# A change to a kernel

A Trainium2 kernel in raw Bass. Each change is traced through the code before it is run; then its result is given, and at the end why.

## The inputs

From the reference program:

~~~python
D_MODEL = 2048
BATCH = 1
SEQ = 256
DEPTH = 1
DEC_BATCH = 1
DEC_SEQ = 32
PAST_LEN = 256
CHUNK = 64
D_SSM = D_MODEL // 2
SSM_GROUP = 16
N_SSM_GROUPS = D_SSM // SSM_GROUP
SSM_STATE = 64
DT_MIN = 0.001
DT_MAX = 0.1
D_CONV = D_MODEL // 2
CONV_WIDTH = 31
CONV_BUF = CONV_WIDTH - 1
N_EXP_GROUPS = 4
EXP_PER_GROUP = 8
N_EXPERTS = N_EXP_GROUPS * EXP_PER_GROUP
TOP_K_INNER = 2
D_EXPERT = D_MODEL // 8
EPS = 1e-6
IN_COLS = D_SSM + 2 * D_CONV + 2 * D_MODEL
kernel_name = "hybrid_s5_conformer_hmoe_stream_step"
~~~

The reference program's inputs, by name, type and shape:

~~~text
x_prompt: float32 [1, 256, 2048]
x_sample: float32 [1, 32, 2048]
state_ssm_re: float32 [1, 1, 64, 64]
state_ssm_im: float32 [1, 1, 64, 64]
cache_conv: float32 [1, 1, 30, 1024]
norm_mix_g: float32 [1, 2048]
w_in: float32 [1, 2048, 7168]
lam_re: float32 [1, 64, 64]
lam_im: float32 [1, 64, 64]
log_dt: float32 [1, 64]
b_re: float32 [1, 64, 64, 16]
b_im: float32 [1, 64, 64, 16]
c_re: float32 [1, 64, 16, 64]
c_im: float32 [1, 64, 16, 64]
d_skip: float32 [1, 64, 16]
w_ssm_glu: float32 [1, 1024, 4096]
conv_w: float32 [1, 31, 1024]
conv_b: float32 [1, 1024]
conv_ln_g: float32 [1, 1024]
conv_ln_b: float32 [1, 1024]
w_conv_out: float32 [1, 1024, 2048]
w_out: float32 [1, 2048, 2048]
norm_ffn_g: float32 [1, 2048]
w_router_group: float32 [1, 2048, 4]
b_router_group: float32 [1, 4]
w_router_expert: float32 [1, 2048, 32]
b_router_expert: float32 [1, 32]
w_exp_gate: float32 [1, 32, 2048, 256]
w_exp_up: float32 [1, 32, 2048, 256]
w_exp_down: float32 [1, 32, 256, 2048]
norm_final_g: float32 [2048]
~~~

## The kernel

This version passes the check below. Parts that the changes do not touch are left out, as marked.

~~~python
import math
from contextlib import ExitStack
import concourse.bass as bass
from concourse import mybir
from concourse.alu_op_type import AluOpType as ALU
F32 = mybir.dt.float32
I32 = mybir.dt.int32
ACT = mybir.ActivationFunctionType
AX = mybir.AxisListType.X
P = 128
D = 2048
KD = D // P
DC = 1024
KC = DC // P
TP, TS = 256, 32
N = TP + TS
TOK, NT = 96, N // 96
G, PS, HC = 64, 64, 16
PAIRS = G // 2
QP = 4
TAPS = 31
PAD = TAPS - 1
VW = PAD + TP + PAD + TS
CW = VW - PAD
SMP = PAD + TP
EXPERTS, EG, EPG, FE = 32, 4, 8, 256
SLOTS = 2 * N
ST = -(-SLOTS // P)
NARROW, WIDE = 64, N
XW_COLS = 800
assert SLOTS - (NARROW + 1) + WIDE <= XW_COLS
DOWN_N = 96
EPS = 1e-6
ROUND = 12582912.0
TWO_PI_1 = 6.28125
TWO_PI_2 = float(int((2 * math.pi - TWO_PI_1) * 2 ** 20) / 2 ** 20)
TWO_PI_3 = 2 * math.pi - TWO_PI_1 - TWO_PI_2
SLOT = 4096
class Slots:
    def __init__(self):
        self.fills = [0, 0, 0]
    def use(self, slot):
        self.fills[slot] += 1
        return self.fills[slot] - 1
    def loop(self, plan, turns):
        first = [self.fills[s] for s in plan]
        for s in plan:
            self.fills[s] += turns
        assert len(set(plan)) == len(plan)
        return first
class Chain:
    def __init__(self, eng, sem):
        self.eng, self.sem, self.n, self.turn = eng, sem, 0, 0
    def __call__(self, ins):
        self.n += 1
        ins.then_inc(self.sem, 1)
        self.eng.wait_ge(self.sem, self.turn + self.n)
    def enter(self, i, per_turn):
        self.turn, self.start, self.per_turn = i * per_turn, self.n, per_turn
    def leave(self, turns):
        assert self.n - self.start == self.per_turn, self.n - self.start
        self.n = self.start + turns * self.per_turn
        self.turn = 0
def build(nc, i_, o_, xt_dram, h_dram, slots_dram):
    ctx = ExitStack()
    with ctx:
        arena = ctx.enter_context(nc.sbuf_tensor("arena", [P, 53000], F32))
        pb = ctx.enter_context(nc.psum_tensor("pb", [P, 8, 512], F32))
        made = {}
        def sem(name):
            if name not in made:
                made[name] = ctx.enter_context(nc.semaphore(name))
            return made[name]
        def at(off, *shape, rows=P):
            size = math.prod(shape)
            v = arena[0:rows, off:off + size]
            if len(shape) == 2:
                v = v.rearrange("p (a b) -> p a b", b=shape[1])
            if len(shape) == 3:
                v = v.rearrange("p (a b c) -> p a b c", b=shape[1], c=shape[2])
            return v
        RING = [s * SLOT for s in range(3)]
        IDENT, ONES, CV, TRI = 12288, 12416, 12544, 13016
        WR, RB = 13112, 13688
        FO = 13828
        S1F = 14340
        IDX = 14352
        CNTI, OFFI = 14364, 14396
        MAG, INJ = 14428, 14460
        FIN = 14524
        PAR = 14652
        REV = 14660
        XN, SG, UT, VP, ALLW = 14888, 19496, 28712, 31016, 33800
        XRI, E, DEC, W, T = 37896, 40200, 42504, 43656, 45960
        ACC, UCUR, BCUR, CCUR = 47112, 47430, 47718, 47974
        ACC2 = 52326
        EL, SBT = 48230, 50278
        PT = 50278
        XNAT = 37896
        XT = SG
        ROWS, LD, BR, CR, CACHE = 44400, 44912, 44928, 45952, 46976
        SPA = 37896
        BBP, CPAD = 40200, 42248
        VOUT = SG + 4608
        YB, MU = 33800, 36104
        SBT2, SQ, MT, HT = 37896, 39048, 42504, 48392
        HROWS = 30824
        XNT, OH, TMP, LGT, XG, Y = 46856, 27688, 29416, 30400, 30824, 14888
        XW, IOT, HIDT, HID, RT = 43624, 44424, 44648, 44840, 45800
        GW_T = 14358
        HN, GF, YG = 46856, 27688, 14888
# ... lines 112 to 114 left out
        c_lr, c_li, c_dt, c_sr, c_si, c_cw = 64, 96, 128, 160, 192, 224
        xn, xt, ht = at(XN, KD, N), at(XT, KD, N), at(HT, KD, N)
        sg, ut, vp = at(SG, 2 * KD, N), at(UT, KC, N), at(VP, KC, VW)
        mt = at(MT, KD, N)
        ring = [at(r, SLOT) for r in RING]
        block = ctx.enter_context(nc.Block())
        w_in = i_["w_in"][0]
        def cols(w, c0, width):
            return w[:, bass.ds(c0, width)].rearrange("(k p) c -> p k c", p=P)
        def slot_view(s, width):
            return ring[s].rearrange("p (k c) -> p k c", c=width)
        U_PLAN = [0, 1, 2, 0]
        V_PLAN, G_PLAN, GLU_PLAN, CO_PLAN, WO_PLAN, EXP_PLAN = [2, 1], [0, 1], [2, 0], [1, 2], [0, 1], [2, 0, 1]
# ... lines 128 to 131 left out
        glu_fill = plan.loop(GLU_PLAN, 4)
        co_fill = plan.loop(CO_PLAN, 2)
        wo_fill = plan.loop(WO_PLAN, 4)
        exp_fill = plan.loop(EXP_PLAN, EXPERTS)
        FIRST = {
# ... lines 137 to 141 left out
        def first_slot(eng, e, wide):
            return eng.value_load(at(OFFI, EXPERTS, rows=1).bitcast(I32)[0:1, bass.ds(e, 1)], min_val=0,
                                  max_val=SLOTS - (NARROW + 1) if wide else SLOTS)
        @block.sync
        def _(sp):
            slots = Slots()
            def load(s, fill, src, width):
                sp.wait_ge(sem(f"block_done{s}"), fill)
                sp.dma_start(slot_view(s, width), src).then_inc(sem(f"slot_full{s}"), 16)
# ... lines 151 to 169 left out
                load(1, f[1] + i, cols(w_in, i * 512 + 3 * DC + 256, 256), 256)
            glu = i_["w_ssm_glu"][0]
            f = slots.loop([2, 0], 4)
            with sp.Fori(0, 4) as i:
                load(2, f[0] + i, cols(glu, i * 512, 512), 512)
                load(0, f[1] + i, cols(glu, i * 512 + D, 512), 512)
            sp.dma_start(at(HT, KD * N), xt_dram).then_inc(sem("ht_in"), 16)
            wco = i_["w_conv_out"][0]
            f = slots.loop([1, 2], 2)
            with sp.Fori(0, 2) as i:
                load(1, f[0] + i, cols(wco, i * 1024, 512), 512)
                load(2, f[1] + i, cols(wco, i * 1024 + 512, 512), 512)
            wo = i_["w_out"][0]
            f = slots.loop([0, 1], 4)
            with sp.Fori(0, 4) as i:
                load(0, f[0] + i, cols(wo, i * 512, 256), 256)
                load(1, f[1] + i, cols(wo, i * 512 + 256, 256), 256)
            gate, up, down = i_["w_exp_gate"][0], i_["w_exp_up"][0], i_["w_exp_down"][0]
            f = slots.loop([2, 0, 1], EXPERTS)
            sp.wait_ge(sem("block_done1"), exp_fill[2])
# ... lines 190 to 197 left out
            for s in range(ST):
                n = min(P, SLOTS - s * P)
                sp.wait_ge(sem("row_act"), 2 * (s + 1))
                sp.wait_ge(sem("row_dve"), 2 * (s + 1))
                sp.dma_start(slots_dram[s * P:s * P + n, :], arena[0:n, s * D:(s + 1) * D]).then_inc(sem("slots_out"), 16)
            o = at(YG, NT, 2, D, rows=TOK)
            for j in range(NT):
                sp.wait_ge(sem("y_done"), j + 1)
# ... lines 206 to 212 left out
        def _(po):
# ... lines 214 to 239 left out
            with po.Fori(0, KC) as i:
# ... lines 241 to 243 left out
                po.wait_ge(sem("rot_done"), 1 + i)
# ... lines 245 to 257 left out
                mag = at(MAG, PAIRS)[:, bass.ds(i * QP, QP)].unsqueeze(2)
                po.tensor_copy(dec[:, :, 1:TP], mag.to_broadcast([P, QP, TP - 1])).then_inc(sem("tab_ready"), 1)
                po.tensor_copy(dec[:, :, TP + 1:N], mag.to_broadcast([P, QP, TS - 1])).then_inc(sem("tab_ready"), 1)
            chain.leave(KC)
            po.wait_ge(sem("block_done1"), wo_fill[1] + 4)
            po.iota(at(IOT, SLOTS, rows=TOK).bitcast(I32), pattern=[[1, SLOTS]], base=0,
                    channel_multiplier=0).then_inc(sem("iota_done"), 1)
            xg = at(XG, KD, XW_COLS)
# ... lines 266 to 268 left out
            def window(e):
                off = po.value_load(at(OFFI, EXPERTS, rows=1).bitcast(I32)[0:1, bass.ds(e, 1)],
                                    min_val=0, max_val=SLOTS)
                po.wait_ge(sem("block_done0"), exp_fill[1] + e)
                po.tensor_copy(at(XW, KD, NARROW), xg[:, :, bass.ds(off, NARROW)]).then_inc(sem("xw_ready"), 1)
# ... lines 274 to 279 left out
            po.wait_ge(sem("slots_out"), 16 * ST)
# ... lines 281 to 289 left out
        def _(pe):
# ... lines 291 to 293 left out
            def mm(out, lhsT, rhs, first, last):
                return pe.matmul(out, lhsT, rhs, start=first, stop=last)
            def products(s, fill, kt, width, rhs, outs, each=None):
                pe.wait_ge(sem(f"slot_full{s}"), (fill + 1) * 16)
                w = slot_view(s, width)
                for c, out in enumerate(outs):
                    for k in range(kt):
                        last = mm(out, w[:, k, c * P:(c + 1) * P], rhs[:, k, :], k == 0, k == kt - 1)
                last.then_inc(sem(f"block_done{s}"), 1)
                return last
            pe.wait_ge(sem("consts"), 5)
            pe.wait_ge(sem("x_in"), 64)
            nat = arena[0:TOK, XNAT:XNAT + NT * D].rearrange(
                "p (j k c) -> p j k c", j=NT, c=P)
            for m in range(KD // 2):
                b = 2 * (m % 2)
                if m >= 2:
                    pe.wait_ge(sem("xt_act" if m % 2 == 0 else "xt_dve"), m // 2)
                for kk in range(2):
                    for j in range(NT):
# ... lines 314 to 316 left out
            def column_sums(src, bank, kt, width, ready, out, per_wait=1):
                for k in range(kt):
                    if k % per_wait == 0:
                        pe.wait_ge(ready[0], ready[1] + k // per_wait + 1)
                    last = mm(pb[:, bank, 0:width], ones, src[:, k, 0:width], k == 0, k == kt - 1)
                last.then_inc(out, 1)
            column_sums(xn, 5, KD, N, (sem("sq1"), 0), sem("ms1"), per_wait=4)
# ... lines 324 to 391 left out
            pe.wait_ge(sem("rot_done"), 1 + KC)
            for n in range(4):
                last = pe.transpose(pb[0:PAIRS, 5, n * P:(n + 1) * P], at(FIN, 4, PAIRS)[:, n, :], ident)
            last.then_inc(sem("fin_t"), 1)
            pe.wait_ge(sem("gelu_done"), 1)
            pe.wait_ge(sem("g_out"), 1 + 16)
            pe.wait_ge(sem("fin_out"), 1)
            f = slots.loop([2, 0], 4)
            def glu_quad(q, fill):
                pe.wait_ge(sem("glua_out"), 1 + q)
                products(2, f[0] + fill, KC, 512, ut, [pb[:, c, 0:N] for c in range(4)])
                pe.wait_ge(sem("glub_out"), 1 + q)
                products(0, f[1] + fill, KC, 512, ut, [pb[:, 4 + c, 0:N] for c in range(4)])
            glu_quad(0, 0)
            pe.wait_ge(sem("conv_done"), KC)
            pe.wait_ge(sem("glub_out"), 1 + 1)
            for c in range(KC):
                last = mm(pb[:, 7, 0:CW], ones, vp[:, c, 0:CW], c == 0, c == KC - 1)
            last.then_inc(sem("mean_done"), 1)
            pe.wait_ge(sem("mu_done"), 1)
            glu_quad(1, 1)
            pe.wait_ge(sem("sq_ln"), 1)
            pe.wait_ge(sem("glub_out"), 1 + 2)
            for c in range(KC):
                last = mm(pb[:, 4, 0:CW], ones, at(SQ, KC, CW)[:, c, :], c == 0, c == KC - 1)
            last.then_inc(sem("var_done"), 1)
            pe.wait_ge(sem("var_read"), 1)
            with pe.Fori(2, 4) as i:
                glu_quad(i, i)
            pe.wait_ge(sem("yb_done"), 1)
            pe.wait_ge(sem("glua_out"), 1 + 4)
            pe.wait_ge(sem("glub_out"), 1 + 4)
            f = slots.loop([1, 2], 2)
            with pe.Fori(0, 2) as i:
                for t in range(2):
                    pe.wait_ge(sem(f"co_out{t}"), 1 + i)
                    products(1 + t, f[t] + i, KC, 512, at(YB, KC, N), [pb[:, 4 * t + c, 0:N] for c in range(4)])
            pe.wait_ge(sem("co_out0"), 1 + 2)
            pe.wait_ge(sem("co_out1"), 1 + 2)
            f = slots.loop([0, 1], 4)
            pe.wait_ge(sem("m_done"), 1)
            with pe.Fori(0, 4) as i:
                for t in range(2):
                    pe.wait_ge(sem(f"wo_out{t}"), 1 + i)
                    products(t, f[t] + i, KD, 256, mt, [pb[:, 2 * t + c, 0:N] for c in range(2)])
            column_sums(xn, 4, KD, N, (sem("sq2"), 0), sem("ms2"), per_wait=4)
            for n in range(NT * 4):
                j, g = divmod(n, 4)
                if n >= 4:
# ... lines 441 to 479 left out
            def gather(h, banks, out):
                for k in range(KD):
                    if k >= 2:
                        pe.wait_ge(out, k - 1)
                    for j in range(NT):
                        last = mm(pb[:, banks[k % 2], 0:N], xnt[:, j, k::KD],
                                  at(OH, NT, SLOTS, rows=TOK)[:, j, h * N:(h + 1) * N], j == 0, j == NT - 1)
                    last.then_inc(sem(f"xg_mm{h}"), 1)
# ... lines 488 to 561 left out
                    pe.wait_ge(sem("row_act" if n % 2 == 0 else "row_dve"), n // 2 - 3)
# ... lines 563 to 567 left out
        def _(act):
            for name in FIRST["act"]:
                act.sem_inc(sem(name), 1)
            def row(tile, at_row, name, pattern="(r c) -> r c", c=P):
                src = i_[name]
                while len(src.shape) > 1:
                    src = src.rearrange("a b -> (a b)") if len(src.shape) == 2 else src[0] if src.shape[0] == 1 else src.rearrange(
                        "a b c -> (a b c)") if len(src.shape) == 3 else src
                n = src.shape[0] // P
                act.dma_start(at(ROWS + tile * P, P)[at_row:at_row + n, :], src.rearrange("(r c) -> r c", c=P))\
                    .then_inc(sem("rows_in"), 16)
# ... lines 579 to 605 left out
            for m in range(0, KD // 2, 2):
                act.wait_ge(sem("xt_t"), m + 1)
                act.activation(xt[:, 2 * m:2 * m + 2, :], pb[:, 0:2, 0:N], ACT.Copy).then_inc(sem("xt_act"), 1)
            def squares(src, n_ready, out):
                for g in range(4):
                    n_ready(g)
                    act.activation(xn[:, 4 * g:4 * g + 4, :], src[:, 4 * g:4 * g + 4, :], ACT.Square).then_inc(out, 1)
            def xt_ready(g):
                act.wait_ge(sem("xt_act"), g + 1)
                act.wait_ge(sem("xt_dve"), g + 1)
            squares(xt, xt_ready, sem("sq1"))
            act.wait_ge(sem("v1"), 1)
            act.activation(at(SBT + N, N), at(SBT, N), ACT.Sqrt).then_inc(sem("sd1"), 1)
            act.wait_ge(sem("cv_t"), 1)
# ... lines 620 to 635 left out
                act.wait_ge(sem("block_done2"), v_fill[0] + i + 1)
# ... lines 637 to 641 left out
            act.wait_ge(sem("xt_out"), 16)
            for g in range(2):
                act.wait_ge(sem("vout_t"), g + 1)
                act.activation(arena[0:PAD, VOUT + g * DC:VOUT + (g + 1) * DC].rearrange("p (a b) -> p a b", b=512),
                               pb[0:PAD, 4 + 2 * g:6 + 2 * g, :], ACT.Copy).then_inc(sem("vout_copied"), 1)
            act.wait_ge(sem("vout_copied"), 2)
            act.dma_start(o_["conv_p"][0, 0], arena[0:PAD, VOUT:VOUT + DC]).then_inc(sem("vout"), 16)
            act.dma_start(o_["conv_s"][0, 0], arena[0:PAD, VOUT + DC:VOUT + 2 * DC]).then_inc(sem("vout"), 16)
            act.wait_ge(sem("vout"), 32)
            act.wait_ge(sem("w_free"), 1)
            act.wait_ge(sem("allw_out"), KC)
# ... lines 653 to 658 left out
                act.wait_ge(sem("rot_done"), 1 + i)
# ... lines 660 to 668 left out
                        act.wait_ge(sem("c_done"), 1 + i)
                        act.activation(at(CCUR, 256), at(ALLW, KC, 512)[:, bass.ds(i, 1), 256:512], ACT.Copy)\
                            .then_inc(sem("ccur_ready"), 1)
            act.wait_ge(sem("ys_done"), 1 + KC)
            act.activation(at(UT, KC * N), at(UT, KC * N), ACT.Gelu_apprx_tanh).then_inc(sem("gelu_done"), 1)
            act.wait_ge(sem("fin_t"), 1)
            act.activation(at(FO, 512, rows=PAIRS), pb[0:PAIRS, 5, :], ACT.Copy).then_inc(sem("fin_out"), 1)
            act.wait_ge(sem("fin_out"), 1)
            for n, name in enumerate(("re_p", "im_p", "re_s", "im_s")):
                act.dma_start(o_[name][0, 0].rearrange("(r g) p -> r (g p)", g=2), at(FO + n * P, P, rows=PAIRS))\
                    .then_inc(sem("fin_dma"), 16)
            def glu_gates(q):
                act.wait_ge(sem("block_done0"), glu_fill[1] + q + 1)
                act.wait_ge(sem("glu_m"), 1 + q)
                act.activation(at(SBT2, 4, N), pb[:, 4:8, 0:N], ACT.Sigmoid).then_inc(sem("glub_out"), 1)
            glu_gates(0)
            act.wait_ge(sem("xc_done"), 1)
            act.activation(at(SQ, KC, CW), vp[:, :, 0:CW], ACT.Square).then_inc(sem("sq_ln"), 1)
            glu_gates(1)
            act.wait_ge(sem("var_read"), 1)
            act.activation(at(MU + CW, CW), at(MU, CW), ACT.Sqrt).then_inc(sem("sd_ln"), 1)
            act.wait_ge(sem("z_done"), 1)
            act.activation(at(SQ, KC, CW), vp[:, :, 0:CW], ACT.Sigmoid).then_inc(sem("z_sig"), 1)
            with act.Fori(2, 4) as i:
                glu_gates(i)
            def ht_ready(g):
                act.wait_ge(sem("wo_out0"), 1 + g + 1)
                act.wait_ge(sem("wo_out1"), 1 + g + 1)
            squares(ht, ht_ready, sem("sq2"))
            for n in range(NT * 4):
                if n == 1:
                    act.wait_ge(sem("v2"), 1)
# ... lines 701 to 731 left out
                    act.wait_ge(sem("block_done2"), exp_fill[0] + e + 1)
# ... lines 733 to 735 left out
                    act.wait_ge(sem("block_done0"), exp_fill[1] + e + 1)
# ... lines 737 to 743 left out
                def wide():
                    off = first_slot(act, e, True)
                    act.wait_ge(sem("block_done2"), exp_fill[0] + e + 1)
                    act.activation(at(HID, 2, WIDE), pb[:, 4:6, 0:WIDE], ACT.Sigmoid).then_inc(sem("sig_done"), 1)
                    act.sem_inc(sem("gate_half"), 1)
                    act.sem_inc(sem("up_half"), 1)
                    act.sem_inc(sem("hid_copied"), 1)
                    for c in range(8):
                        act.wait_ge(sem("down_done"), 1 + e * KD + c + 1)
                        act.activation(y[:, c, bass.ds(off, WIDE)], pb[:, c % 2, 0:WIDE], ACT.Copy)\
                            .then_inc(sem("down_act"), 1)
# ... lines 755 to 765 left out
            for n in range(0, 4 * ST, 2):
                rows = min(P, SLOTS - n // 4 * P)
                act.wait_ge(sem("row_t"), n + 1)
                act.activation(arena[0:rows, n * 512:(n + 1) * 512], pb[0:rows, n % 8, :], ACT.Copy).then_inc(sem("row_act"), 1)
            yg = at(YG, NT, 2, D, rows=TOK)
            for j in range(NT):
                act.wait_ge(sem("sum_done"), j + 1)
# ... lines 773 to 775 left out
            act.wait_ge(sem("vout"), 32)
            act.wait_ge(sem("fin_dma"), 64)
        @block.vector
        def _(dve):
# ... lines 780 to 789 left out
            def root(total, size, var, scale, v_sem, sd_sem, extra=None):
                vv, sd, tt = var
                chain(v.tensor_scalar(vv, total, scale, EPS, ALU.mult, ALU.add))
                v_sem_ins = v.tensor_copy(tt, vv)
                v_sem_ins.then_inc(v_sem, 1)
                dve.wait_ge(sd_sem[0], sd_sem[1])
                chain(v.reciprocal(sd, sd))
                chain(v.tensor_tensor(tt, sd, sd, ALU.mult))
                chain(v.tensor_tensor(tt, tt, vv, ALU.mult))
                chain(v.tensor_scalar(tt, tt, -0.5, 1.5, ALU.mult, ALU.add))
                chain(v.tensor_tensor(sd, sd, tt, ALU.mult))
                return sd
# ... lines 802 to 907 left out
                def turn(dst, a1, b1, a2, b2, op):
                    v.tensor_tensor(dst, a1, b1, ALU.mult).then_inc(sem("dve_chain"), 1)
                    chain.n += 1
                    chain(v.tensor_tensor(tt, a2, b2, ALU.mult))
                    chain(v.tensor_tensor(dst, dst, tt, op))
# ... lines 913 to 936 left out
                def wk(k):
                    return cv[:, bass.ds(i + (c_cw + k * KC), 1)]
                v.memset(at(PAR + 3, 1), 0.0).then_inc(sem("rot_done"), 1)
                sums = (a1, at(ACC2, CW).unsqueeze(1))
                def step(ins):
                    ins.then_inc(sem("dve_chain"), 1)
                    chain.n += 1
# ... lines 944 to 955 left out
                v.tensor_tensor(vp[:, bass.ds(i, 1), 0:CW], sums[0], sums[1], ALU.add).then_inc(sem("conv_done"), 1)
            chain.leave(KC)
            sb = at(SBT2, 4, N)
            dve.wait_ge(sem("g_out"), 1 + 16)
            def glu_products(q):
                dve.wait_ge(sem("block_done2"), glu_fill[0] + q + 1)
                dve.wait_ge(sem("glub_out"), 1 + q + 1)
                v.tensor_tensor(sb, pb[:, 0:4, 0:N], sb, ALU.mult).then_inc(sem("glua_out"), 1)
                dve.wait_ge(sem("glua_out"), 1 + q + 1)
                quad = bass.ds(q * 4, 4)
                v.tensor_tensor(mt[:, quad, :], sb, sg[:, quad, :], ALU.mult).then_inc(sem("glu_m"), 1)
            glu_products(0)
            mu, sd, t3, t4 = (at(MU + n * CW, CW) for n in range(4))
            dve.wait_ge(sem("mean_done"), 1)
            v.tensor_scalar(mu, pb[:, 7, 0:CW], 1.0 / DC, None, ALU.mult).then_inc(sem("mu_done"), 1)
            dve.wait_ge(sem("mu_done"), 1)
            dve.wait_ge(sem("conv_done"), KC)
# ... lines 973 to 985 left out
            for c in range(KC):
                chain(v.tensor_scalar(vp[:, c, 0:CW], vp[:, c, 0:CW], cv[:, c_lg + c:c_lg + c + 1],
                                      cv[:, c_lb + c:c_lb + c + 1], ALU.mult, ALU.add))
            v.memset(at(PAR + 4, 1), 0.0).then_inc(sem("z_done"), 1)
            dve.wait_ge(sem("z_sig"), 1)
            yb, sq = at(YB, KC, N), at(SQ, KC, CW)
            v.tensor_tensor(yb[:, :, 0:TP], vp[:, :, 0:TP], sq[:, :, 0:TP], ALU.mult)
            v.tensor_tensor(yb[:, :, TP:N], vp[:, :, SMP:CW], sq[:, :, SMP:CW], ALU.mult).then_inc(sem("yb_done"), 1)
            with dve.Fori(2, 4) as i:
                glu_products(i)
            dve.wait_ge(sem("glu_m"), 1 + 4)
            with dve.Fori(0, 2) as i:
                chain.enter(i, 2)
                for t in range(2):
                    q = bass.ds(i * 8 + 4 * t, 4)
                    qb = bass.ds(i * 8 + 4 * t + KD, 4)
                    dve.wait_ge(sem(f"block_done{1 + t}"), co_fill[t] + i + 1)
                    v.tensor_tensor(sb, pb[:, 4 * t:4 * t + 4, 0:N], sg[:, qb, :], ALU.mult).then_inc(sem(f"co_out{t}"), 1)
                    dve.wait_ge(sem(f"co_out{t}"), 1 + i + 1)
                    chain(v.tensor_tensor(mt[:, q, :], mt[:, q, :], sb, ALU.add))
            chain.leave(2)
            v.memset(at(PAR + 4, 1), 0.0).then_inc(sem("m_done"), 1)
            dve.wait_ge(sem("ht_in"), 16)
            with dve.Fori(0, 4) as i:
                for t in range(2):
# ... lines 1011 to 1014 left out
            dve.wait_ge(sem("ms2"), 1)
# ... lines 1016 to 1019 left out
            def rt(off, *shape):
                return at(RT + off, *shape, rows=TOK)
            def bc(x, n):
                return x.unsqueeze(2).to_broadcast([TOK, NT, n])
# ... lines 1024 to 1034 left out
            def best(x, n, m, e, onehot):
                chain(v.tensor_reduce(m, x, AX, ALU.max))
                chain(v.tensor_tensor(e, x, bc(m, n), ALU.is_equal))
                chain(v.tensor_tensor(e, e, rev[:, 0:n].unsqueeze(1).to_broadcast([TOK, NT, n]), ALU.mult))
                chain(v.tensor_reduce(wm, e, AX, ALU.max))
                chain(v.tensor_tensor(onehot, e, bc(wm, n), ALU.is_equal))
# ... lines 1041 to 1107 left out
                    dve.wait_ge(sem("block_done0"), exp_fill[1] + e + 1)
# ... lines 1109 to 1129 left out
            for n in range(1, 4 * ST, 2):
                rows = min(P, SLOTS - n // 4 * P)
                dve.wait_ge(sem("row_t"), n + 1)
                v.tensor_copy(arena[0:rows, n * 512:(n + 1) * 512], pb[0:rows, n % 8, :]).then_inc(sem("row_dve"), 1)
            yg = at(YG, NT, 2, D, rows=TOK)
            dve.wait_ge(sem("h_back"), 16)
            dve.wait_ge(sem("gf_in"), 16)
# ... lines 1137 to 1154 left out
_OUTS = {
# ... lines 1156 to 1159 left out
def kernel(**inputs):
# ... lines 1161 to 1164 left out
    arrays, ins, outs = {}, {}, {}
    for name, a in inputs.items():
        a = np.ascontiguousarray(a)
        arrays["in_" + name] = a
        ins[name] = nc.dram_tensor("in_" + name, a.shape, mybir.dt.from_np(a.dtype), kind="ExternalInput").ap()
    for name, shape in _OUTS.items():
        outs[name] = nc.dram_tensor("out_" + name, shape, F32, kind="ExternalOutput").ap()
    xt_dram = nc.dram_tensor("xt_keep", (P, KD * N), F32, kind="Internal").ap()
    slots_dram = nc.dram_tensor("slot_rows", (SLOTS, D), F32, kind="Internal").ap()
    h_dram = nc.dram_tensor("h_keep", (N, D), F32, kind="Internal").ap()
# ... lines 1175 to 1178 left out
~~~

## The check

Each version is built for the chip and then run in the instruction-level simulator with its race detector on. The run must end, and the outputs must be finite and agree with the reference within bounds. A version can fail by a data race, a semaphore race, a deadlock, NaN or inf, wrong values, a read of memory that it has not written, or a refusal by the build. The simulator fills memory that was never written with NaN and refuses most reads of bytes that still belong to an earlier tile.

## Change 1, to the kernel above

~~~diff
--- before.py
+++ after.py
@@ -5,6 +5,7 @@
 from concourse.alu_op_type import AluOpType as ALU
 F32 = mybir.dt.float32
 I32 = mybir.dt.int32
+F32R = mybir.dt.float32r
 ACT = mybir.ActivationFunctionType
 AX = mybir.AxisListType.X
 P = 128
@@ -36,6 +37,8 @@
 TWO_PI_2 = float(int((2 * math.pi - TWO_PI_1) * 2 ** 20) / 2 ** 20)
 TWO_PI_3 = 2 * math.pi - TWO_PI_1 - TWO_PI_2
 SLOT = 4096
+RING_SIZE = 3 * SLOT
+ARENA_AT = 16512
 class Slots:
     def __init__(self):
         self.fills = [0, 0, 0]
@@ -64,7 +67,8 @@
 def build(nc, i_, o_, xt_dram, h_dram, slots_dram):
     ctx = ExitStack()
     with ctx:
-        arena = ctx.enter_context(nc.sbuf_tensor("arena", [P, 53000], F32))
+        weights = nc.alloc_sbuf_tensor_at("weights", [P, RING_SIZE], F32, offset=ARENA_AT)
+        arena = nc.alloc_sbuf_tensor_at("arena", [P, 53000 - RING_SIZE], F32, offset=ARENA_AT + 4 * RING_SIZE)
         pb = ctx.enter_context(nc.psum_tensor("pb", [P, 8, 512], F32))
         made = {}
         def sem(name):
@@ -73,12 +77,14 @@
             return made[name]
         def at(off, *shape, rows=P):
             size = math.prod(shape)
-            v = arena[0:rows, off:off + size]
+            v = weights[0:rows, off:off + size] if off < RING_SIZE else arena[0:rows, off - RING_SIZE:off - RING_SIZE + size]
             if len(shape) == 2:
                 v = v.rearrange("p (a b) -> p a b", b=shape[1])
             if len(shape) == 3:
                 v = v.rearrange("p (a b c) -> p a b c", b=shape[1], c=shape[2])
             return v
+        def stretch(name, off, size, dtype=F32R):
+            return nc.alloc_sbuf_tensor_at(name, [P, size], dtype, offset=ARENA_AT + 4 * off)
         RING = [s * SLOT for s in range(3)]
         IDENT, ONES, CV, TRI = 12288, 12416, 12544, 13016
         WR, RB = 13112, 13688
@@ -104,6 +110,12 @@
         VOUT = SG + 4608
         YB, MU = 33800, 36104
         SBT2, SQ, MT, HT = 37896, 39048, 42504, 48392
+        WH, UH, YH, MH = XN, HT, HT + KC * N, UT
+        u_full, y_full, m_full = stretch("u_full", UT, KC * N, F32), stretch("y_full", YB, KC * N, F32), stretch("m_full", MT, KD * N, F32)
+        w_high, w_low = stretch("w_high", WH, 4096), stretch("w_low", 0, 3 * SLOT)
+        u_high, u_low = stretch("u_high", UH, KC * N), stretch("u_low", UT, KC * N)
+        y_high, y_low = stretch("y_high", YH, KC * N), stretch("y_low", YB, KC * N)
+        m_high, m_low = stretch("m_high", MH, KD * N), stretch("m_low", MT, KD * N)
         HROWS = 30824
         XNT, OH, TMP, LGT, XG, Y = 46856, 27688, 29416, 30400, 30824, 14888
         XW, IOT, HIDT, HID, RT = 43624, 44424, 44648, 44840, 45800
@@ -115,7 +127,6 @@
         c_lr, c_li, c_dt, c_sr, c_si, c_cw = 64, 96, 128, 160, 192, 224
         xn, xt, ht = at(XN, KD, N), at(XT, KD, N), at(HT, KD, N)
         sg, ut, vp = at(SG, 2 * KD, N), at(UT, KC, N), at(VP, KC, VW)
-        mt = at(MT, KD, N)
         ring = [at(r, SLOT) for r in RING]
         block = ctx.enter_context(nc.Block())
         w_in = i_["w_in"][0]
@@ -170,10 +181,9 @@
                 load(1, f[1] + i, cols(w_in, i * 512 + 3 * DC + 256, 256), 256)
             glu = i_["w_ssm_glu"][0]
             f = slots.loop([2, 0], 4)
-            with sp.Fori(0, 4) as i:
-                load(2, f[0] + i, cols(glu, i * 512, 512), 512)
-                load(0, f[1] + i, cols(glu, i * 512 + D, 512), 512)
-            sp.dma_start(at(HT, KD * N), xt_dram).then_inc(sem("ht_in"), 16)
+            for i in range(4):
+                load(2, f[0] + i, cols(glu, i * 512 + D, 512), 512)
+                load(0, f[1] + i, cols(glu, i * 512, 512), 512)
             wco = i_["w_conv_out"][0]
             f = slots.loop([1, 2], 2)
             with sp.Fori(0, 2) as i:
@@ -181,9 +191,13 @@
                 load(2, f[1] + i, cols(wco, i * 1024 + 512, 512), 512)
             wo = i_["w_out"][0]
             f = slots.loop([0, 1], 4)
-            with sp.Fori(0, 4) as i:
-                load(0, f[0] + i, cols(wo, i * 512, 256), 256)
-                load(1, f[1] + i, cols(wo, i * 512 + 256, 256), 256)
+            load(0, f[0], cols(wo, 0, 256), 256)
+            load(1, f[1], cols(wo, 256, 256), 256)
+            sp.wait_ge(sem("co_out1"), 1 + 2)
+            sp.dma_start(at(HT, KD * N), xt_dram).then_inc(sem("ht_in"), 16)
+            with sp.Fori(0, 3) as i:
+                load(0, i + (f[0] + 1), cols(wo, i * 512 + 512, 256), 256)
+                load(1, i + (f[1] + 1), cols(wo, i * 512 + 768, 256), 256)
             gate, up, down = i_["w_exp_gate"][0], i_["w_exp_up"][0], i_["w_exp_down"][0]
             f = slots.loop([2, 0, 1], EXPERTS)
             sp.wait_ge(sem("block_done1"), exp_fill[2])
@@ -199,7 +213,7 @@
                 n = min(P, SLOTS - s * P)
                 sp.wait_ge(sem("row_act"), 2 * (s + 1))
                 sp.wait_ge(sem("row_dve"), 2 * (s + 1))
-                sp.dma_start(slots_dram[s * P:s * P + n, :], arena[0:n, s * D:(s + 1) * D]).then_inc(sem("slots_out"), 16)
+                sp.dma_start(slots_dram[s * P:s * P + n, :], at(s * D, D, rows=n)).then_inc(sem("slots_out"), 16)
             o = at(YG, NT, 2, D, rows=TOK)
             for j in range(NT):
                 sp.wait_ge(sem("y_done"), j + 1)
@@ -259,6 +273,25 @@
                 po.tensor_copy(dec[:, :, 1:TP], mag.to_broadcast([P, QP, TP - 1])).then_inc(sem("tab_ready"), 1)
                 po.tensor_copy(dec[:, :, TP + 1:N], mag.to_broadcast([P, QP, TS - 1])).then_inc(sem("tab_ready"), 1)
             chain.leave(KC)
+            def low_half(s, half, n):
+                po.wait_ge(sem("w_high"), n + 1)
+                o = s * SLOT + half * 2048
+                po.tensor_tensor(w_low[:, o:o + 2048], weights[:, o:o + 2048], w_high[:, half * 2048:(half + 1) * 2048], ALU.subtract)\
+                    .then_inc(sem("w_low"), 1)
+            def low(s, block):
+                for half in range(2):
+                    low_half(s, half, 2 * block + half)
+            low_half(GLU_PLAN[0], 0, 0)
+            for half in range(2):
+                po.wait_ge(sem("u_high"), half + 1)
+                part = slice(half * 4 * N, (half + 1) * 4 * N)
+                po.tensor_tensor(u_low[:, part], u_full[:, part], u_high[:, part], ALU.subtract).then_inc(sem("u_low"), 1)
+            low_half(GLU_PLAN[0], 1, 1)
+            low(GLU_PLAN[1], 1)
+            for first, turns, slots_ in ((2, 3, GLU_PLAN), (8, 2, CO_PLAN), (12, 4, WO_PLAN)):
+                with po.Fori(0, turns) as i:
+                    for t in range(2):
+                        low(slots_[t], i * 2 + (first + t))
             po.wait_ge(sem("block_done1"), wo_fill[1] + 4)
             po.iota(at(IOT, SLOTS, rows=TOK).bitcast(I32), pattern=[[1, SLOTS]], base=0,
                     channel_multiplier=0).then_inc(sem("iota_done"), 1)
@@ -301,10 +334,33 @@
                         last = mm(out, w[:, k, c * P:(c + 1) * P], rhs[:, k, :], k == 0, k == kt - 1)
                 last.then_inc(sem(f"block_done{s}"), 1)
                 return last
+            def split_products(s, block, kt, width, high, low, outs, readies=()):
+                kh = kt // 2
+                wl = w_low[:, s * SLOT:(s + 1) * SLOT].rearrange("p (k c) -> p k c", c=width)
+                xh, xl = (t[:, 0:kt * N].rearrange("p (k n) -> p k n", n=N) for t in (high, low))
+                for half in range(2):
+                    wh = w_high[:, half * 2048:(half + 1) * 2048].rearrange("p (k c) -> p k c", c=width)
+                    ks = range(half * kh, (half + 1) * kh)
+                    pe.wait_ge(sem("w_high"), 2 * block + (half + 1))
+                    if readies:
+                        pe.wait_ge(sem(readies[0]), half + 1)
+                    for c, out in enumerate(outs):
+                        for k in ks:
+                            mm(out, wh[:, k - half * kh, c * P:(c + 1) * P], xh[:, k, :], k == 0, False)
+                    if readies:
+                        pe.wait_ge(sem(readies[1]), half + 1)
+                    for c, out in enumerate(outs):
+                        for k in ks:
+                            last = mm(out, wh[:, k - half * kh, c * P:(c + 1) * P], xl[:, k, :], False, False)
+                    last.then_inc(sem("w_high_used"), 1)
+                    pe.wait_ge(sem("w_low"), 2 * block + (half + 1))
+                    for c, out in enumerate(outs):
+                        for k in ks:
+                            last = mm(out, wl[:, k, c * P:(c + 1) * P], xh[:, k, :], False, k == kt - 1)
+                last.then_inc(sem(f"block_done{s}"), 1)
             pe.wait_ge(sem("consts"), 5)
             pe.wait_ge(sem("x_in"), 64)
-            nat = arena[0:TOK, XNAT:XNAT + NT * D].rearrange(
-                "p (j k c) -> p j k c", j=NT, c=P)
+            nat = at(XNAT, NT * D, rows=TOK).rearrange("p (j k c) -> p j k c", j=NT, c=P)
             for m in range(KD // 2):
                 b = 2 * (m % 2)
                 if m >= 2:
@@ -393,23 +449,21 @@
             for n in range(4):
                 last = pe.transpose(pb[0:PAIRS, 5, n * P:(n + 1) * P], at(FIN, 4, PAIRS)[:, n, :], ident)
             last.then_inc(sem("fin_t"), 1)
-            pe.wait_ge(sem("gelu_done"), 1)
             pe.wait_ge(sem("g_out"), 1 + 16)
             pe.wait_ge(sem("fin_out"), 1)
-            f = slots.loop([2, 0], 4)
-            def glu_quad(q, fill):
+            def glu_quad(q):
+                pe.wait_ge(sem("glub_out"), 1 + q)
+                split_products(2, q * 2, KC, 512, u_high, u_low, [pb[:, 4 + c, 0:N] for c in range(4)], ("u_high", "u_low"))
                 pe.wait_ge(sem("glua_out"), 1 + q)
-                products(2, f[0] + fill, KC, 512, ut, [pb[:, c, 0:N] for c in range(4)])
-                pe.wait_ge(sem("glub_out"), 1 + q)
-                products(0, f[1] + fill, KC, 512, ut, [pb[:, 4 + c, 0:N] for c in range(4)])
-            glu_quad(0, 0)
+                split_products(0, q * 2 + 1, KC, 512, u_high, u_low, [pb[:, c, 0:N] for c in range(4)])
+            glu_quad(0)
             pe.wait_ge(sem("conv_done"), KC)
             pe.wait_ge(sem("glub_out"), 1 + 1)
             for c in range(KC):
                 last = mm(pb[:, 7, 0:CW], ones, vp[:, c, 0:CW], c == 0, c == KC - 1)
             last.then_inc(sem("mean_done"), 1)
             pe.wait_ge(sem("mu_done"), 1)
-            glu_quad(1, 1)
+            glu_quad(1)
             pe.wait_ge(sem("sq_ln"), 1)
             pe.wait_ge(sem("glub_out"), 1 + 2)
             for c in range(KC):
@@ -417,24 +471,24 @@
             last.then_inc(sem("var_done"), 1)
             pe.wait_ge(sem("var_read"), 1)
             with pe.Fori(2, 4) as i:
-                glu_quad(i, i)
+                glu_quad(i)
             pe.wait_ge(sem("yb_done"), 1)
             pe.wait_ge(sem("glua_out"), 1 + 4)
             pe.wait_ge(sem("glub_out"), 1 + 4)
-            f = slots.loop([1, 2], 2)
             with pe.Fori(0, 2) as i:
                 for t in range(2):
                     pe.wait_ge(sem(f"co_out{t}"), 1 + i)
-                    products(1 + t, f[t] + i, KC, 512, at(YB, KC, N), [pb[:, 4 * t + c, 0:N] for c in range(4)])
+                    split_products(1 + t, i * 2 + (8 + t), KC, 512, y_high, y_low, [pb[:, 4 * t + c, 0:N] for c in range(4)])
             pe.wait_ge(sem("co_out0"), 1 + 2)
             pe.wait_ge(sem("co_out1"), 1 + 2)
-            f = slots.loop([0, 1], 4)
-            pe.wait_ge(sem("m_done"), 1)
             with pe.Fori(0, 4) as i:
                 for t in range(2):
                     pe.wait_ge(sem(f"wo_out{t}"), 1 + i)
-                    products(t, f[t] + i, KD, 256, mt, [pb[:, 2 * t + c, 0:N] for c in range(2)])
-            column_sums(xn, 4, KD, N, (sem("sq2"), 0), sem("ms2"), per_wait=4)
+                    split_products(t, i * 2 + (12 + t), KD, 256, m_high, m_low, [pb[:, 2 * t + c, 0:N] for c in range(2)],
+                                   ("m_high", "m_low") if t == 0 else ())
+            for plan_, turns in ((GLU_PLAN, 4), (CO_PLAN, 2), (WO_PLAN, 4)):
+                slots.loop(plan_, turns)
+            column_sums(at(SG, KD, N), 4, KD, N, (sem("sq2"), 0), sem("ms2"), per_wait=4)
             for n in range(NT * 4):
                 j, g = divmod(n, 4)
                 if n >= 4:
@@ -606,14 +660,14 @@
             for m in range(0, KD // 2, 2):
                 act.wait_ge(sem("xt_t"), m + 1)
                 act.activation(xt[:, 2 * m:2 * m + 2, :], pb[:, 0:2, 0:N], ACT.Copy).then_inc(sem("xt_act"), 1)
-            def squares(src, n_ready, out):
+            def squares(src, dst, n_ready, out):
                 for g in range(4):
                     n_ready(g)
-                    act.activation(xn[:, 4 * g:4 * g + 4, :], src[:, 4 * g:4 * g + 4, :], ACT.Square).then_inc(out, 1)
+                    act.activation(dst[:, 4 * g:4 * g + 4, :], src[:, 4 * g:4 * g + 4, :], ACT.Square).then_inc(out, 1)
             def xt_ready(g):
                 act.wait_ge(sem("xt_act"), g + 1)
                 act.wait_ge(sem("xt_dve"), g + 1)
-            squares(xt, xt_ready, sem("sq1"))
+            squares(xt, xn, xt_ready, sem("sq1"))
             act.wait_ge(sem("v1"), 1)
             act.activation(at(SBT + N, N), at(SBT, N), ACT.Sqrt).then_inc(sem("sd1"), 1)
             act.wait_ge(sem("cv_t"), 1)
@@ -642,11 +696,11 @@
             act.wait_ge(sem("xt_out"), 16)
             for g in range(2):
                 act.wait_ge(sem("vout_t"), g + 1)
-                act.activation(arena[0:PAD, VOUT + g * DC:VOUT + (g + 1) * DC].rearrange("p (a b) -> p a b", b=512),
+                act.activation(at(VOUT + g * DC, DC, rows=PAD).rearrange("p (a b) -> p a b", b=512),
                                pb[0:PAD, 4 + 2 * g:6 + 2 * g, :], ACT.Copy).then_inc(sem("vout_copied"), 1)
             act.wait_ge(sem("vout_copied"), 2)
-            act.dma_start(o_["conv_p"][0, 0], arena[0:PAD, VOUT:VOUT + DC]).then_inc(sem("vout"), 16)
-            act.dma_start(o_["conv_s"][0, 0], arena[0:PAD, VOUT + DC:VOUT + 2 * DC]).then_inc(sem("vout"), 16)
+            act.dma_start(o_["conv_p"][0, 0], at(VOUT, DC, rows=PAD)).then_inc(sem("vout"), 16)
+            act.dma_start(o_["conv_s"][0, 0], at(VOUT + DC, DC, rows=PAD)).then_inc(sem("vout"), 16)
             act.wait_ge(sem("vout"), 32)
             act.wait_ge(sem("w_free"), 1)
             act.wait_ge(sem("allw_out"), KC)
@@ -669,8 +723,26 @@
                         act.wait_ge(sem("c_done"), 1 + i)
                         act.activation(at(CCUR, 256), at(ALLW, KC, 512)[:, bass.ds(i, 1), 256:512], ACT.Copy)\
                             .then_inc(sem("ccur_ready"), 1)
+            def high_half(s, fill, half, n):
+                act.wait_ge(sem(f"slot_full{s}"), (fill + 1) * 16)
+                if not (isinstance(n, int) and n < 2):
+                    act.wait_ge(sem("w_high_used"), n - 1)
+                    act.wait_ge(sem("w_low"), n - 1)
+                act.activation(w_high[:, half * 2048:(half + 1) * 2048], weights[:, s * SLOT + half * 2048:s * SLOT + (half + 1) * 2048], ACT.Copy)\
+                    .then_inc(sem("w_high"), 1)
+            def high(s, fill, block):
+                for half in range(2):
+                    high_half(s, fill, half, 2 * block + half)
+            high_half(GLU_PLAN[0], glu_fill[0], 0, 0)
             act.wait_ge(sem("ys_done"), 1 + KC)
-            act.activation(at(UT, KC * N), at(UT, KC * N), ACT.Gelu_apprx_tanh).then_inc(sem("gelu_done"), 1)
+            act.wait_ge(sem("rot_done"), 1 + KC)
+            act.wait_ge(sem("conv_done"), KC)
+            for half in range(2):
+                part = slice(half * 4 * N, (half + 1) * 4 * N)
+                act.activation(u_full[:, part], at(UT, KC * N)[:, part], ACT.Gelu_apprx_tanh).then_inc(sem("gelu_done"), 1)
+                act.wait_ge(sem("gelu_done"), half + 1)
+                act.activation(u_high[:, part], u_full[:, part], ACT.Copy).then_inc(sem("u_high"), 1)
+            high_half(GLU_PLAN[0], glu_fill[0], 1, 1)
             act.wait_ge(sem("fin_t"), 1)
             act.activation(at(FO, 512, rows=PAIRS), pb[0:PAIRS, 5, :], ACT.Copy).then_inc(sem("fin_out"), 1)
             act.wait_ge(sem("fin_out"), 1)
@@ -678,23 +750,34 @@
                 act.dma_start(o_[name][0, 0].rearrange("(r g) p -> r (g p)", g=2), at(FO + n * P, P, rows=PAIRS))\
                     .then_inc(sem("fin_dma"), 16)
             def glu_gates(q):
-                act.wait_ge(sem("block_done0"), glu_fill[1] + q + 1)
+                act.wait_ge(sem("block_done2"), glu_fill[0] + q + 1)
                 act.wait_ge(sem("glu_m"), 1 + q)
                 act.activation(at(SBT2, 4, N), pb[:, 4:8, 0:N], ACT.Sigmoid).then_inc(sem("glub_out"), 1)
+            high(0, glu_fill[1], 1)
             glu_gates(0)
+            high(2, glu_fill[0] + 1, 2)
             act.wait_ge(sem("xc_done"), 1)
             act.activation(at(SQ, KC, CW), vp[:, :, 0:CW], ACT.Square).then_inc(sem("sq_ln"), 1)
+            high(0, glu_fill[1] + 1, 3)
             glu_gates(1)
+            high(2, glu_fill[0] + 2, 4)
             act.wait_ge(sem("var_read"), 1)
             act.activation(at(MU + CW, CW), at(MU, CW), ACT.Sqrt).then_inc(sem("sd_ln"), 1)
+            high(0, glu_fill[1] + 2, 5)
+            glu_gates(2)
+            high(2, glu_fill[0] + 3, 6)
             act.wait_ge(sem("z_done"), 1)
             act.activation(at(SQ, KC, CW), vp[:, :, 0:CW], ACT.Sigmoid).then_inc(sem("z_sig"), 1)
-            with act.Fori(2, 4) as i:
-                glu_gates(i)
+            high(0, glu_fill[1] + 3, 7)
+            glu_gates(3)
+            for first, turns, slots_, fills in ((8, 2, CO_PLAN, co_fill), (12, 4, WO_PLAN, wo_fill)):
+                with act.Fori(0, turns) as i:
+                    for t in range(2):
+                        high(slots_[t], i + fills[t], i * 2 + (first + t))
             def ht_ready(g):
                 act.wait_ge(sem("wo_out0"), 1 + g + 1)
                 act.wait_ge(sem("wo_out1"), 1 + g + 1)
-            squares(ht, ht_ready, sem("sq2"))
+            squares(ht, at(SG, KD, N), ht_ready, sem("sq2"))
             for n in range(NT * 4):
                 if n == 1:
                     act.wait_ge(sem("v2"), 1)
@@ -766,7 +849,7 @@
             for n in range(0, 4 * ST, 2):
                 rows = min(P, SLOTS - n // 4 * P)
                 act.wait_ge(sem("row_t"), n + 1)
-                act.activation(arena[0:rows, n * 512:(n + 1) * 512], pb[0:rows, n % 8, :], ACT.Copy).then_inc(sem("row_act"), 1)
+                act.activation(at(n * 512, 512, rows=rows), pb[0:rows, n % 8, :], ACT.Copy).then_inc(sem("row_act"), 1)
             yg = at(YG, NT, 2, D, rows=TOK)
             for j in range(NT):
                 act.wait_ge(sem("sum_done"), j + 1)
@@ -957,13 +1040,14 @@
             chain.leave(KC)
             sb = at(SBT2, 4, N)
             dve.wait_ge(sem("g_out"), 1 + 16)
+            m_all = m_full[:, :].rearrange("p (k n) -> p k n", n=N)
             def glu_products(q):
-                dve.wait_ge(sem("block_done2"), glu_fill[0] + q + 1)
+                dve.wait_ge(sem("block_done0"), glu_fill[1] + q + 1)
                 dve.wait_ge(sem("glub_out"), 1 + q + 1)
                 v.tensor_tensor(sb, pb[:, 0:4, 0:N], sb, ALU.mult).then_inc(sem("glua_out"), 1)
                 dve.wait_ge(sem("glua_out"), 1 + q + 1)
                 quad = bass.ds(q * 4, 4)
-                v.tensor_tensor(mt[:, quad, :], sb, sg[:, quad, :], ALU.mult).then_inc(sem("glu_m"), 1)
+                v.tensor_tensor(m_all[:, quad, :], sb, sg[:, quad, :], ALU.mult).then_inc(sem("glu_m"), 1)
             glu_products(0)
             mu, sd, t3, t4 = (at(MU + n * CW, CW) for n in range(4))
             dve.wait_ge(sem("mean_done"), 1)
@@ -988,23 +1072,34 @@
                                       cv[:, c_lb + c:c_lb + c + 1], ALU.mult, ALU.add))
             v.memset(at(PAR + 4, 1), 0.0).then_inc(sem("z_done"), 1)
             dve.wait_ge(sem("z_sig"), 1)
-            yb, sq = at(YB, KC, N), at(SQ, KC, CW)
-            v.tensor_tensor(yb[:, :, 0:TP], vp[:, :, 0:TP], sq[:, :, 0:TP], ALU.mult)
-            v.tensor_tensor(yb[:, :, TP:N], vp[:, :, SMP:CW], sq[:, :, SMP:CW], ALU.mult).then_inc(sem("yb_done"), 1)
+            sq = at(SQ, KC, CW)
+            yb = y_full[:, :].rearrange("p (k n) -> p k n", n=N)
+            chain(v.tensor_tensor(yb[:, :, 0:TP], vp[:, :, 0:TP], sq[:, :, 0:TP], ALU.mult))
+            chain(v.tensor_tensor(yb[:, :, TP:N], vp[:, :, SMP:CW], sq[:, :, SMP:CW], ALU.mult))
+            chain(v.tensor_scalar(y_high[:, :], y_full[:, :], 1.0, None, ALU.mult))
+            v.tensor_tensor(y_low[:, :], y_full[:, :], y_high[:, :], ALU.subtract).then_inc(sem("yb_done"), 1)
             with dve.Fori(2, 4) as i:
                 glu_products(i)
             dve.wait_ge(sem("glu_m"), 1 + 4)
             with dve.Fori(0, 2) as i:
-                chain.enter(i, 2)
+                chain.enter(i, 4)
                 for t in range(2):
                     q = bass.ds(i * 8 + 4 * t, 4)
+                    mh, ml, mf = (x[:, :].rearrange("p (k n) -> p k n", n=N)[:, q, :] for x in (m_high, m_low, m_full))
                     qb = bass.ds(i * 8 + 4 * t + KD, 4)
                     dve.wait_ge(sem(f"block_done{1 + t}"), co_fill[t] + i + 1)
                     v.tensor_tensor(sb, pb[:, 4 * t:4 * t + 4, 0:N], sg[:, qb, :], ALU.mult).then_inc(sem(f"co_out{t}"), 1)
                     dve.wait_ge(sem(f"co_out{t}"), 1 + i + 1)
-                    chain(v.tensor_tensor(mt[:, q, :], mt[:, q, :], sb, ALU.add))
+                    chain(v.tensor_tensor(mf, mf, sb, ALU.add))
+                    ins = v.tensor_scalar(mh, mf, 1.0, None, ALU.mult)
+                    if t == 0:
+                        chain(ins)
+                        chain(v.tensor_tensor(ml, mf, mh, ALU.subtract))
+                    else:
+                        ins.then_inc(sem("m_high"), 1)
+                        dve.wait_ge(sem("m_high"), i + 1)
+                        v.tensor_tensor(ml, mf, mh, ALU.subtract).then_inc(sem("m_low"), 1)
             chain.leave(2)
-            v.memset(at(PAR + 4, 1), 0.0).then_inc(sem("m_done"), 1)
             dve.wait_ge(sem("ht_in"), 16)
             with dve.Fori(0, 4) as i:
                 for t in range(2):
@@ -1130,7 +1225,7 @@
             for n in range(1, 4 * ST, 2):
                 rows = min(P, SLOTS - n // 4 * P)
                 dve.wait_ge(sem("row_t"), n + 1)
-                v.tensor_copy(arena[0:rows, n * 512:(n + 1) * 512], pb[0:rows, n % 8, :]).then_inc(sem("row_dve"), 1)
+                v.tensor_copy(at(n * 512, 512, rows=rows), pb[0:rows, n % 8, :]).then_inc(sem("row_dve"), 1)
             yg = at(YG, NT, 2, D, rows=TOK)
             dve.wait_ge(sem("h_back"), 16)
             dve.wait_ge(sem("gf_in"), 16)
~~~

### Trace

1. Hunks, in order.
- Constants: F32R, RING_SIZE = 12288 words, ARENA_AT = 16512.
- `arena` becomes `weights` plus `arena` at fixed offsets. `at` picks one, and `stretch` makes named overlays.
- Overlays: w_high on XN, w_low on the ring, u_high/y_high on HT, u_low on UT, y_low on YB, m_high on UT, m_low on MT. `mt` goes.
- sync: GLU loads swapped and unrolled, `ht_in` DMA moved behind `co_out1`, WO loads split 1+3, `slots_dram` store through `at`.
- gpsimd: `low_half`/`low`, `u_low`.
- tensor: `split_products`, `glu_quad` bank order, CO/WO, column sums from SG.
- scalar: `squares` takes a destination, `high_half`, split Gelu, gates unrolled.
- vector: `glu_products` waits on slot 0, y split, m split, `m_done` gone, row copies through `at`.

2. Space. 16512 + 53000·4 = 228512 bytes, against 224 KiB = 229376; 864 bytes remain. The start clears the 16384-byte scratch. The last overlay, y_high, starts at 48392+2304 = 50696 and ends at exactly 53000. It fits.

3. Does any rewritten `at` straddle the two tensors? Row copies reach n = 19: 9728+512 = 10240 < 12288. Stores reach 8192+2048 = 10240. VOUT and XNAT lie wholly above 12288. None straddles. Left-out lines using `arena` directly cannot be checked.

4. Operand rules. Matmuls read only F32R names, each written under its own name: w_high, u_high by ScalarE; w_low, u_low by GpSimd; the y and m names by VectorE. Every GpSimd operand is in SBUF, so its PSUM ban is not touched. `products` elsewhere remains F32.

5. Block numbering. GLU q uses blocks 2q (slot 2) and 2q+1 (slot 0), 0 to 7; CO 8 to 11; WO 12 to 19. GpSimd does 0 and 1 by hand, then `(2, 3, GLU_PLAN)` gives 2..7, then 8..11 and 12..19. ScalarE does the same sequence. All three counts end at 40. Width 512 gives 2048/512 = 4 = kh, width 256 gives 8 = kh, so the slices agree.

6. Is a w_high half overwritten while in use? Trip n=2 waits `w_high_used` ≥ 1 and `w_low` ≥ 1, meaning user 0 is done on both engines. n=17 waits 16, covering n=15, the same half; n=39 waits 38, covering n=37. TensorE increments in block, half order. Closed by `act.wait_ge(sem("w_high_used"), n - 1)` and its twin.

7. In-place w_low. ScalarE reads the half, increments `w_high`; GpSimd waits n+1, overwrites; TensorE waits `w_low`; the reload waits `block_done`, which sits on the last low product. Ordered end to end.

8. Could the first w_high write, now ahead of `ys_done`, hit xn while gate products still read it? `slot_full2` shows that the previous slot-2 user finished, but not that the gate phase's last products on slots 0 and 1 did, so it does not close this. The gates' sigmoids can only be done by ScalarE, and the count of 16 in `g_out` is two per turn of KC=8, fitting the nested ScalarE loop whose tail is printed. If those are there, ScalarE has waited on every gate product before it arrives. The deciding lines are left out, so a small doubt remains.

9. u_high covers 48392..50696, over EL (48230..50278) and the start of PT (50278). ScalarE waits `ys_done` 1+KC, `rot_done` 1+KC, `conv_done` KC before it. The last uses of EL and PT are left out. y_high covers the rest of PT and ACC2; VectorE writes it after its own conv loop and after TensorE's mean and variance.

10. TensorE drops `gelu_done`, but its first product waits `u_high` ≥ 1, which follows the Gelu and `ys_done`. Banks 4..7 are first written after that; bank 5 also has `fin_out`. In-place u_low: GpSimd waits `u_high` half+1, TensorE waits `u_low` before the xl pass. Closed.

11. Swapped GLU. Slot 2 now holds `i * 512 + D`, outputs banks 4..7; Sigmoid waits `block_done2`. Slot 0 holds the first half, banks 0..3; VectorE waits `block_done0`. Rewriting 4..7 waits `glub_out` ≥ 1+q, 0..3 waits `glua_out` ≥ 1+q. No engine pair shares a bank unsynchronised.

12. Accumulation: start only at k=0 of the first high pass; each out has its own bank, so no `first_mm` clears another group (the Trainium skill's PSUM page makes the clear whole-bank). Stop is at low k=kt-1, half 1. The sum hh+hl+lh omits only the low·low term, far below the bounds expected.

13. Is there a cycle through ScalarE's order? Block 1 precedes gates(0): n=2,3 need block 0's high use, available. Block 2 (n=4,5) needs block 1, which needs only `glua_out` ≥ 1, already seeded. Block 3 comes after `xc_done`; mean needs `glub_out` ≥ 2, already given. It needs block 2, released by `mu_done`. Block 4 needs block 3, hence `glua_out` ≥ 2 from products(0). Variance needs `glub_out` ≥ 3 from gates(1). Block 5 needs block 4 after `var_read`. gates(2) needs `glu_m` ≥ 3 and block 6 needs block 5, hence `glua_out` ≥ 3: products(1), whose call is left out, but its inputs from gates(1) already exist. Block 7 needs block 6, with `glub_out` ≥ 4 given; TensorE's block 7 needs products(2), after `z_sig`, already issued. No cycle.

14. CO on VectorE. Chain calls: t=0 three, t=1 one; `chain.enter(i, 4)` agrees. `m_high` reaches 1 after quads 0..7, 2 after 8..15, equal to kh=8 halves. m_low is in place after the add and m_high are waited for. m_high (28712..33320) covers u_low and vp: TensorE's u reads precede `block_done1` of CO, and vp's last ScalarE read precedes `z_sig`. Closed. The yb stages are each chained before `yb_done`.

15. HT reload: sync waits `co_out1` ≥ 3, seeded 1 plus two; VectorE counts it only after `block_done2`, so y_high and u_high are read out. WO's first loads come earlier and VectorE waits `ht_in`. WO fills are f, then f+1..f+3, four each. Squares into SG start after `wo_out`, behind VectorE's last sg read. TensorE's `slots.loop` calls still total the same fills.

16. Weighing. Nothing printed fails. The riskiest new accesses are w_high over xn and u_high over EL/PT; the latter is guarded by `act.wait_ge(sem("rot_done"), 1 + KC)` with `ys_done`, the former by ScalarE's own gate work, partly unseen. If it fails, a data race there is likeliest. The forecast is a pass.

Verdict before the run: it passes the check (chance of passing: 78 in 100).

### Result

The version passed the check.

## Why change 1 passed

A near version failed with a data race:

~~~text
RaceCondition: Single-core race (core 0)
WRITE(w_high_54) without proper synchronization with prior op READ(w_high_54) which is Pool instruction #98, but this WRITE is only synchronized with Pool instructions through #97.
Prior Instruction I-335 :  PL TensorTensor wait:S[w_high]>=2 out=[dt.float32r@w_low_55_set+10240:[[12288, 128], [1, 2048]]] in=[dt.float32@weights_49_set+10240:[[12288, 128], [1, 2048]], dt.float32r@w_high_54_set+2048:[[4096, 128], [1, 2048]]] op=AluOpType.subtract  update:S[w_low]++1
[cut]
~~~

From that version to this one:

~~~diff
--- before.py
+++ after.py
@@ -128,5 +128,4 @@
         xn, xt, ht = at(XN, KD, N), at(XT, KD, N), at(HT, KD, N)
         sg, ut, vp = at(SG, 2 * KD, N), at(UT, KC, N), at(VP, KC, VW)
-        mt = at(MT, KD, N)
         ring = [at(r, SLOT) for r in RING]
         block = ctx.enter_context(nc.Block())
@@ -490,5 +489,5 @@
             for plan_, turns in ((GLU_PLAN, 4), (CO_PLAN, 2), (WO_PLAN, 4)):
                 slots.loop(plan_, turns)
-            column_sums(xn, 4, KD, N, (sem("sq2"), 0), sem("ms2"), per_wait=4)
+            column_sums(at(SG, KD, N), 4, KD, N, (sem("sq2"), 0), sem("ms2"), per_wait=4)
             for n in range(NT * 4):
                 j, g = divmod(n, 4)
@@ -662,12 +661,12 @@
                 act.wait_ge(sem("xt_t"), m + 1)
                 act.activation(xt[:, 2 * m:2 * m + 2, :], pb[:, 0:2, 0:N], ACT.Copy).then_inc(sem("xt_act"), 1)
-            def squares(src, n_ready, out):
+            def squares(src, dst, n_ready, out):
                 for g in range(4):
                     n_ready(g)
-                    act.activation(xn[:, 4 * g:4 * g + 4, :], src[:, 4 * g:4 * g + 4, :], ACT.Square).then_inc(out, 1)
+                    act.activation(dst[:, 4 * g:4 * g + 4, :], src[:, 4 * g:4 * g + 4, :], ACT.Square).then_inc(out, 1)
             def xt_ready(g):
                 act.wait_ge(sem("xt_act"), g + 1)
                 act.wait_ge(sem("xt_dve"), g + 1)
-            squares(xt, xt_ready, sem("sq1"))
+            squares(xt, xn, xt_ready, sem("sq1"))
             act.wait_ge(sem("v1"), 1)
             act.activation(at(SBT + N, N), at(SBT, N), ACT.Sqrt).then_inc(sem("sd1"), 1)
@@ -729,4 +728,5 @@
                 if not (isinstance(n, int) and n < 2):
                     act.wait_ge(sem("w_high_used"), n - 1)
+                    act.wait_ge(sem("w_low"), n - 1)
                 act.activation(w_high[:, half * 2048:(half + 1) * 2048], weights[:, s * SLOT + half * 2048:s * SLOT + (half + 1) * 2048], ACT.Copy)\
                     .then_inc(sem("w_high"), 1)
@@ -778,5 +778,5 @@
                 act.wait_ge(sem("wo_out0"), 1 + g + 1)
                 act.wait_ge(sem("wo_out1"), 1 + g + 1)
-            squares(ht, ht_ready, sem("sq2"))
+            squares(ht, at(SG, KD, N), ht_ready, sem("sq2"))
             for n in range(NT * 4):
                 if n == 1:
~~~

The easiest break is reuse of the two `w_high` halves. Each half has two readers on different engines. TensorE multiplies by it, and GpSimd subtracts it in `low_half`. ScalarE refills half 1 at n=3, and `w_high_used` covers TensorE alone. The line that covers GpSimd is `act.wait_ge(sem("w_low"), n - 1)`: at n=3 it waits for 2, so the subtraction of n=1 has completed.

The near version lacked that line. Its message names I-335, reading `w_high_54_set+2048` and writing `w_low_55_set+10240` (slot 2, half 1) after `S[w_high]>=2`: the subtraction of n=1. The unnamed write is likely ScalarE's n=3 copy. "Only through #97" fits. GpSimd issues the second `u_low` subtraction just before this one, and TensorE waits `u_low` for 2 before it gives `w_high_used` its second count. So the old wait reached #97 and not #98.

The deciding rule comes from the message: a write must be ordered after every earlier read of the same bytes. The skill page on the big picture says engines run in parallel and synchronize only through semaphores. On a chip the unguarded copy could overwrite a half that GpSimd is still reading (not run).

The trace in hindsight. The forecast was right. Step 6 decided it: it paired both waits with both readers, and its counts for n=2, 17 and 39 recount correctly. Step 4's "Matmuls read only F32R names" is false: the mean still multiplies `ones` by `vp[:, c, 0:CW]`, and `vp` is made by `at` in F32 (the line that makes `ones` is left out). Step 14's "covers u_low and vp" is false for vp: m_high ends at 33320, vp at 31016 + 8·348 = 33800. Steps 8 and 9 rested on left-out lines, step 13 partly (products(1)), and step 12's error bound was a guess. The pass settles, for the simulator, the doubts over XN, EL and PT and that bound.

To carry over. When a shared staging buffer gains readers on two engines, check that each refill waits on a completion count from each reader, or on one given behind a wait for the other reader's count, as `w_high` needs both `w_high_used` and `w_low`.
